# A change to a kernel

A Trainium2 kernel in raw Bass for eight cores. Each change is traced through the code before it is run; then its result is given, and at the end why.

## The inputs

From the reference program:

~~~python
D_MODEL = 1024
BATCH = 1
SEQ = 2048
DEPTH = 1
N_MEM = 256
GLA_HEADS = 4
GLA_DK = D_MODEL // 16
GLA_DV = D_MODEL // 8
GLA_RANK = 16
GLA_GATE_NORM = 16.0
GLA_CHUNK = 64
SB_HEADS = 4
SB_DH = D_MODEL // 16
SB_BLOCK = 128
SB_GROUPS = 8
MEM_HEADS = 4
MEM_DH = D_MODEL // 16
GLA_QK_W = GLA_HEADS * GLA_DK
GLA_V_W = GLA_HEADS * GLA_DV
SB_W = SB_HEADS * SB_DH
MEM_W = MEM_HEADS * MEM_DH
D_MIX = GLA_V_W + SB_W + MEM_W
SPLIT_NAMES = ("gla_q", "gla_k", "gla_v", "gla_gate", "gla_alpha",
               "sb_q", "sb_k", "sb_v", "sb_gate", "mem_q", "mem_gate")
SPLIT_SIZES = (GLA_QK_W, GLA_QK_W, GLA_V_W, GLA_V_W, GLA_RANK,
               SB_W, SB_W, SB_W, SB_W, MEM_W, MEM_W)
D_IN = 3088
ALPHA = (2.0 * DEPTH) ** 0.25
BETA = (8.0 * DEPTH) ** -0.25
LN_EPS = 1e-5
RMS_EPS = 1e-6
kernel_name = "gla_stickbreaking_memxattn_deepnorm_hybrid"
_drawn_inputs = setup_inputs
def setup_inputs(seed: int = 0) -> dict:
    key = jax.random.key(seed)
    ks = jax.random.split(key, 10)
    x = jax.random.normal(ks[0], (BATCH, SEQ, D_MODEL), jnp.float32)
    mem = jax.random.normal(ks[1], (BATCH, N_MEM, D_MODEL), jnp.float32)
    col_scale = np.full((D_IN,), D_MODEL ** -0.5, np.float32)
    off = 0
    for name, n in zip(SPLIT_NAMES, SPLIT_SIZES):
        if name in ("gla_v", "sb_v"):
            col_scale[off:off + n] *= BETA
        off += n
    w_in = jax.random.normal(ks[2], (DEPTH, D_MODEL, D_IN), jnp.float32) * jnp.asarray(col_scale)
    w_alpha2 = jax.random.normal(ks[3], (DEPTH, GLA_RANK, GLA_QK_W), jnp.float32) * GLA_RANK ** -0.5
    b_alpha = 0.1 * jax.random.normal(ks[4], (DEPTH, GLA_QK_W), jnp.float32)
    gla_norm_w = 1.0 + 0.02 * jax.random.normal(ks[5], (DEPTH, GLA_DV), jnp.float32)
    mkv_scale = np.concatenate([np.full((MEM_W,), D_MODEL ** -0.5, np.float32),
                                np.full((MEM_W,), D_MODEL ** -0.5 * BETA, np.float32)])
    w_mem_kv = jax.random.normal(ks[6], (DEPTH, D_MODEL, 2 * MEM_W), jnp.float32) * jnp.asarray(mkv_scale)
    w_out = jax.random.normal(ks[7], (DEPTH, D_MIX, D_MODEL), jnp.float32) * (D_MIX ** -0.5 * BETA)
    ln_g = 1.0 + 0.02 * jax.random.normal(ks[8], (DEPTH, D_MODEL), jnp.float32)
    ln_b = 0.02 * jax.random.normal(ks[9], (DEPTH, D_MODEL), jnp.float32)
    return {"x": x, "mem": mem, "w_in": w_in, "w_alpha2": w_alpha2, "b_alpha": b_alpha,
            "gla_norm_w": gla_norm_w, "w_mem_kv": w_mem_kv, "w_out": w_out,
            "ln_g": ln_g, "ln_b": ln_b}
def setup_inputs(seed=0):
    import zlib
    import numpy as np
    out = dict(_drawn_inputs(seed))
    spreads = {}
    factors = {'mem': 6.657,
     'b_alpha': 6.255,
     'gla_norm_w': 43.02,
     'w_mem_kv': 5.744,
     'ln_g': 8.984,
     'ln_b': 8.555}
    for name, (base, spread) in spreads.items():
        noise = np.random.default_rng([zlib.crc32(name.encode()), seed]).standard_normal(out[name].shape)
        drawn = base * np.exp(spread * noise) if base else spread * noise
        out[name] = __import__('jax').numpy.asarray(drawn.astype(out[name].dtype))
    for name, factor in factors.items():
        out[name] = (out[name] * factor).astype(out[name].dtype)
    return out
~~~

## The kernel

This version passes the check below. Parts that the changes do not touch are left out, as marked.

~~~python
import concourse.bass as bass
from concourse import mybir
from concourse.alu_op_type import AluOpType as ALU
from contextlib import ExitStack
F32 = mybir.dt.float32
F32R = mybir.dt.float32r
I32 = mybir.dt.int32
AX = mybir.AxisListType
ACT = mybir.ActivationFunctionType
CORES = 8
P = 128
T = 2048
D = 1024
KC = D // P
OWN = T // CORES
TILES = OWN // P
NPAIR = T // OWN
NPRE = NPAIR - 1
BANK = 512
N_MEM = 256
GLA_H, DK, DV, RANK = 4, 64, 128, 16
SB_H, DH = 4, 64
MEM_H = 4
PAIRS = GLA_H // 2
W = PAIRS * P
MB = N_MEM // P
HW = SB_H * DH
# ... lines 28 to 40 left out
XQ = 4
GATE_COLS = [GG, GG + 2 * P, SG, MG]
X_OWN = 2
HALF, LO_ROW, BIAS_ROW = P // 2, 2 * RANK, 3 * RANK
STACK = HALF + BIAS_ROW + 1
W_EARLY = (GLA_H, GLA_H + 1)
RAW = KC // 2 * VKA
def load_table(nc, table):
    nc.scalar.add_instruction(mybir.InstLoadActFuncSet(name=nc.get_next_instruction_name(), ins=[], outs=[],
# ... lines 50 to 56 stand in the diff
    MEM = 0
    unit_at = {name: n for n, name in enumerate(UNITS)}
    item_at = {name: n for n, name in enumerate(ITEMS)}
    place = {"ga": "x1", "gk": "va", "gq": "vb", "mq": "x1", "sq": "va", "gv0": "wk", "km": "vb", "vm": "x1", "wk": "wk"}
    reader = {"wk": "gv0", "mq": "ga", "sq": "gk", "km": "gq", "vm": "mq", "wvka0": "sq", "wvka1": "km", "next": "vm"}
    dram = {"mem": ins["memT"].rearrange("p k t -> p (k t)"), "next": ins["xT"][0].rearrange("p k t -> p (k t)"),
            "km": ins["w_mem"][0], "vm": ins["w_mem"][1], "wk": ins["w_k"]}
# ... lines 64 to 69 left out
    with ExitStack() as ctx:
        sb = lambda n, s, d=F32: ctx.enter_context(nc.sbuf_tensor(n, s, d))
        sem = lambda n: ctx.enter_context(nc.semaphore(n))
        ga_raw = sb("ga_raw", [P, KC * RANK + PAIRS])
        mem_words = [sb(f"mem_words_{part}", [P, MEM_H * OWN + 2 * N_MEM], F32R) for part in ("hi", "lo")]
# ... lines 75 to 81 left out
        w2 = sb("w2", [2 * RANK, GLA_H * DK])
        b2 = ga_raw[:, KC * RANK:]
        logit, soft = o_sb[:, 0:PAIRS, :], o_sb[:, PAIRS:2 * PAIRS, :]
# ... lines 85 to 99 left out
        x_loaded, x_rounded, x_split = [sem(f"own_x_loaded{q}") for q in range(XQ)], sem("own_x_rounded"), sem("own_x_split")
# ... lines 101 to 103 left out
        made = sem("constants_made")
# ... lines 105 to 108 left out
        logit_ready, logit_taken, abs_taken, soft_exp, log_done, la_done, summed = (sem(n) for n in (
            "own_logit_ready", "logit_taken", "abs_taken", "soft_exp", "log_done", "own_la_done", "summed"))
        g_copied, diffs, abs_done, fac_done, m_done = (sem(n) for n in (
# ... lines 112 to 158 left out
        def x_quarter(q, *xs):
            ks = slice(q * KC // XQ, (q + 1) * KC // XQ)
# ... lines 161 to 171 left out
        def _(sp):
            for q in range(XQ):
                sp.dma_start(quarter_raw(q), ins["x_gk"][q]).then_inc(x_loaded[q], 16)
            sp.dma_start(ga_raw[:, :], ins["w_ga"]).then_inc(ga_loaded, 16)
            sp.dma_start(w2[:, :], ins["w_alpha2"]).then_inc(dec_loaded, 16)
            for n in range(2):
                sp.dma_start(parts(f"gq{n}")[0], dram[f"gq{n}"]).then_inc(loaded[2] if n else gq0_loaded, 16)
            for n, name in list(enumerate(LOADS))[RS:]:
                if n == RS:
                    sp.wait_ge(x_split, XQ)
                    sp.wait_ge(*split_done(f"gk{XQ - 1}"))
                elif LOADS[n - RS] == "gq":
                    sp.wait_ge(*split_done("gq1"))
                elif LOADS[n - RS] != "gk":
                    sp.wait_ge(*split_done(LOADS[n - RS]))
                sp.dma_start(raw_of(n)[:, 0:dram[name].shape[-1]], dram[name]).then_inc(loaded[n % RS], 16)
        @block.gpsimd
        def _(pool):
            nc.gpsimd.memset(places("ga")[0][:, 0:KC * P].bitcast(F32), 0.0).then_inc(pads_set, 1)
            pool.wait_ge(pads_set, 1)
            for pad in mq_pad:
                for half in range(2):
                    rows = slice((1 - half) * DH, (2 - half) * DH)
                    nc.gpsimd.memset(pad[rows, half::2, :].bitcast(F32), 0.0).then_inc(pads_set, 1)
# ... lines 196 to 203 stand in the diff
                                    pattern=[[-1, P]], channel_multiplier=1).then_inc(made, 1)
            nc.gpsimd.memset(level_mask[:, :, :], 1.0).then_inc(mask_step, 1)
            nc.gpsimd.memset(spread, 0.0).then_inc(spread_set, 1)
            for l, c in enumerate(LEVELS):
                for n, (base, sign) in enumerate(((0, 1), (c - 1, -1))):
                    view = level_mask[:, l, :].rearrange("p (b r) -> p b r", r=c)
                    pool.wait_ge(mask_step, 1 + 2 * l + n)
                    nc.gpsimd.affine_select(out=view, in_=view, compare_op=ALU.is_ge, fill=0.0, base=base,
                                            pattern=[[-2 * c * sign, P // (2 * c)], [0, c]],
                                            channel_multiplier=sign).then_inc(mask_step, 1)
# ... lines 214 to 220 stand in the diff
            def round_item(name):
                if name == "ga":
                    act.wait_ge(pads_set, 1)
# ... lines 224 to 233 left out
                raw, hi, _ = parts(name)
                nc.scalar.activation(hi, raw, ACT.Copy).then_inc(rounded, 1)
            def take(name):
# ... lines 237 to 251 left out
                else:
                    to = q_both if name == "sq" else mq_pad[0]
                    for half in range(2):
                        rows = slice(half * DH, (half + 1) * DH)
# ... lines 256 to 265 left out
            def take_g(s):
                act.wait_ge(summed, PAIRS * (s + 1))
                nc.scalar.activation(fac[:, s, FROM_START, :].rearrange("p (a t) -> p a t", t=P),
                                     gsum[:, :, s * P:(s + 1) * P], ACT.Copy, scale=1.0 / GATE_NORM).then_inc(g_copied, 1)
# ... lines 270 to 288 left out
            def spread_queries(s, b):
# ... lines 290 to 294 left out
                for l, c in list(enumerate(LEVELS))[2 * b:2 * b + 2]:
                    for half in range(2):
                        rows = slice(half * DK, (half + 1) * DK)
# ... lines 298 to 347 left out
        def _(dve):
            def split_item(name):
                dve.wait_ge(rounded, item_at[name] + 1)
                raw, hi, lo = parts(name)
                nc.vector.tensor_tensor(lo, raw, hi.bitcast(F32), ALU.subtract).then_inc(split, 1)
            def take(name):
# ... lines 354 to 358 left out
                if name in ("sq", "mq"):
                    hi, lo = (q_both, q_both) if name == "sq" else mq_pad
                    for half in range(2):
                        rows = slice(half * DH, (half + 1) * DH)
# ... lines 363 to 374 left out
            def maxima(s):
# ... lines 376 to 379 left out
                nc.vector.tensor_scalar(top[:, s, :], top[:, s, :], -SCALE, None, ALU.mult).then_inc(top_done, 1)
            def take_memory(s):
# ... lines 382 to 385 left out
                nc.vector.tensor_tensor(mem_out[:, s, :].rearrange("p (h d) -> p h d", d=DH),
                                        mo_ps[:, s, :].rearrange("p (h d) -> p h d", d=DH),
                                        inverse[:, s, :].rearrange("p (h a) -> p h a", a=1).to_broadcast([P, MEM_H, DH]),
                                        ALU.mult).then_inc(mo_read, 1)
# ... lines 390 to 392 left out
            def multiply(s):
                dve.wait_ge(fac_done, s + 1)
                dve.wait_ge(*taken("gq"))
                for l, c in enumerate(LEVELS):
                    view = blocks(fac[:, s, l, :], c)
                    nc.vector.tensor_tensor(view, roles(s, c), view, ALU.mult)
                if s == 0:
                    nc.vector.tensor_tensor(fac[:, s, TO_END, :], qk[:, s, 0:W], fac[:, s, TO_END, :], ALU.mult)
                    nc.vector.tensor_copy(end_decay[:, :], fac[:, s, FROM_START, :].rearrange(
# ... lines 402 to 408 stand in the diff
                    if l:
                        dve.wait_ge(overlaid, s * (NL + 1) + l)
                    dve.wait_ge(*((lev_ready, 4 * s + l // 2 + 1) if l < NL else (kq_ready, s + 1)))
                    if l == NL:
                        ins_ = nc.vector.copy_predicated(
                            att[:, s], ident[:, :].bitcast(I32).rearrange("p (h t) -> p h t", h=1).to_broadcast([P, GLA_H, P]),
# ... lines 415 to 423 left out
            for q in range(XQ):
                dve.wait_ge(x_rounded, q + 1)
                (hi, lo), raw = x_quarter(q, x_hi, x_lo)
                nc.vector.tensor_tensor(lo, raw, hi.bitcast(F32), ALU.subtract).then_inc(x_split, 1)
# ... lines 428 to 440 left out
            nc.vector.scalar_tensor_tensor(soft[:, :, :], logit[:, :, :], 0.0, soft[:, :, :], ALU.min, ALU.subtract
                                           ).then_inc(la_done, 1)
            dve.wait_ge(la_done, 1)
            dve.wait_ge(unit_set, 1)
            for s in range(TILES):
                for a in range(PAIRS):
                    cols = slice(s * P, (s + 1) * P)
# ... lines 448 to 474 left out
        def _(pe):
            def run(name, *between):
# ... lines 477 to 497 left out
                elif name == "gk":
                    for q in range(XQ):
                        pe.wait_ge(x_split, q + 1)
# ... lines 501 to 536 left out
            def scores(s):
# ... lines 538 to 540 left out
                for h in range(MEM_H):
                    out_ = wide_ps[:, h // 2, h % 2 * N_MEM:(h % 2 + 1) * N_MEM]
                    q = [m[:, h, s * P:(s + 1) * P] for m in mq_pad]
                    for n, (a, b) in enumerate(three_passes(*q, km[0][:, h // 2, :], km[1][:, h // 2, :])):
                        last = nc.tensor.matmul(out_, a, b, start=(n == 0), stop=(n == 2))
# ... lines 546 to 552 stand in the diff
                last.then_inc(pt_ready, 1)
            def memory_output(s):
                pe.wait_ge(pt_done, s + 1)
# ... lines 556 to 573 left out
            def keys_queries(s):
                if s:
                    pe.wait_ge(overlaid, s * (NL + 1))
                for odd in range(2):
                    if odd:
                        pe.wait_ge(even_done, s + 1)
                    for h in range(odd, GLA_H, 2):
                        rows, a = head_rows(h), h // 2
                        last = nc.tensor.matmul(kq_ps[:, h * P:(h + 1) * P], qk[rows, s, a * P:(a + 1) * P],
# ... lines 583 to 589 stand in the diff
                last.then_inc(turned, 1)
            run("gk")
            run("ga")
# ... lines 593 to 606 left out
def stick_prefix(nc, ins, x_hi, x_lo, x_raw, wk, wvka, q_both, v_ps, kt_ps, ident, k_all, ga_all, o_sb, gate, w2_raw, w2, low_0, k_ps):
    NUNIT = NPAIR * SB_H
    SIG, PROD = 2, 3
# ... lines 610 to 615 left out
    with ExitStack() as ctx:
        sb = lambda n, s, d=F32: ctx.enter_context(nc.sbuf_tensor(n, s, d))
        ps = lambda n, s: ctx.enter_context(nc.psum_tensor(n, s, F32))
        sem = lambda n: ctx.enter_context(nc.semaphore(n))
# ... lines 620 to 625 left out
        wT = [sb(f"wT_{part}", [P, 2, 2, TILES, P], F32R) for part in ("hi", "lo")]
# ... lines 627 to 630 left out
        x_rounded, x_split = sem("pre_x_rounded"), sem("pre_x_split")
# ... lines 632 to 643 left out
        QUARTERS = SB_H
# ... lines 645 to 649 left out
        def quarter(j, h):
            ks = slice(h * KC // QUARTERS, (h + 1) * KC // QUARTERS)
# ... lines 652 to 685 left out
        def _(pool):
# ... lines 687 to 690 left out
            for n in range(SB_H):
                pool.wait_ge(sig_done, n + 1)
                for t in range(TILES):
                    for buf, fill in ((beta, 0.0), (keep, 1.0)):
                        part = buf[:, n % SIG, t, :]
# ... lines 696 to 700 left out
        def _(act):
            def round_x(j, h):
# ... lines 703 to 705 left out
                raw, hi, _ = quarter(j, h)
# ... lines 707 to 890 left out
        def _(pe):
# ... lines 892 to 958 left out
            def weighted_sum(n):
# ... lines 960 to 963 left out
                for i in range(2):
                    for part in range(2):
                        last = nc.tensor.matmul(ob[:, h, :], v_both[:, j % 2, i, h, :, :].rearrange("p b d -> p (b d)"),
# ... lines 967 to 969 left out
                                                skip_group_check=True)
# ... lines 971 to 985 left out
            for n in range(NUNIT):
# ... lines 987 to 996 left out
                if 1 <= j < LAST and h == 0:
                    pe.wait_ge(x_split, QUARTERS * j)
# ... lines 999 to 1006 left out
                run(todo, half, len(todo))
                if n:
# ... lines 1009 to 1015 stand in the diff
        sem = lambda n: ctx.enter_context(nc.semaphore(n))
        X_AT = lambda p: (NPRE + len(GATE_COLS) + 1 + p) % 2
        K_READ = 2 * D // (2 * HW)
        x_raw = [x_words[:, X_AT(n), 0:2 * D].rearrange("p (i d) -> p i d", d=D) for n in range(2)]
        own_hi, own_lo = x_hi[:, X_OWN], x_lo[:, X_OWN]
# ... lines 1021 to 1036 stand in the diff
        x_loaded = [sem(f"xn_loaded{s}") for s in range(2)]
        low_set, low_turned, low_rounded, low_copied, low_done = (sem(n) for n in (
            "low_set", "low_turned", "low_rounded", "low_copied", "low_done"))
        rounded_set, la_rounded, la_split = sem("rounded_set"), sem("la_rounded"), sem("la_split")
        logit_ready, abs_done, exp_done, ln_done, la_done = (sem(n) for n in (
            "logit_ready", "abs_done", "sp_exp_done", "ln_done", "la_done"))
# ... lines 1043 to 1049 stand in the diff
        v1_ready, v1_taken = sem("v1_ready"), sem("v1_taken")
        mem_turned, ahead_gated, ahead_rounded = (sem(n) for n in ("mem_turned", "ahead_gated", "ahead_rounded"))
        mem_ps = mt[:, 6:8, :].rearrange("p k c -> p (k c)").rearrange("p (a t) -> p a t", t=P)
        v1_ps = s_ps[:, :, :].rearrange("p a c -> p (a c)").rearrange("p (i c) -> p i c", i=TILES)
        block = ctx.enter_context(nc.Block())
        def low_columns(b):
            cols = slice((b - 1) * BANK, min(b * BANK, NPRE * OWN - BANK))
            return cols, mt[0:RANK].rearrange("p k c -> p (k c)")[:, cols]
        @block.sync
        def _(sp):
            for p in range(NPRE):
                if p >= 2:
                    sp.wait_ge(x_split, 2 * (p - 1))
                if p:
                    sp.dma_start(x_raw[p % 2], ins["x_pre"][p]).then_inc(x_loaded[p % 2], 16)
                with nc.allow_non_contiguous_dma(reason="128 weights, once"):
# ... lines 1066 to 1080 stand in the diff
                pool.wait_ge(low_rounded, b)
                if b > 1:
                    pool.wait_ge(low_copied, b - 1)
                cols, _ = low_columns(b)
                nc.gpsimd.tensor_copy(low_t[HALF:HALF + RANK, cols], low_t[0:RANK, cols].bitcast(F32)).then_inc(low_copied, 1)
            pool.wait_ge(low_copied, KC // 2 - 1)
        @block.scalar
        def _(act):
            def softplus(p):
# ... lines 1090 to 1096 stand in the diff
                act.wait_ge(abs_done, p + 1)
                nc.scalar.activation(view, view, ACT.Exp, scale=-1.0).then_inc(exp_done, 1)
                act.wait_ge(exp_done, p + 1)
                nc.scalar.activation(view, view, ACT.Ln, bias=1.0).then_inc(ln_done, 1)
            def round_la(p):
                act.wait_ge(la_done, p + 1)
                if p >= 2:
                    act.wait_ge(cum_ready, 2 * (p - 1) + 1)
                nc.scalar.activation(la_parts[0][:, p % 2], la[:, p % 2], ACT.Copy).then_inc(la_rounded, 1)
            def decays(p, i):
                act.wait_ge(cum_ready, 2 * p + 2 - i)
                if p >= 2 and i:
                    act.wait_ge(kd_split, p - 1)
                nc.scalar.activation(dec[:, p % 2, i, :], cum[:, 0:W], ACT.Exp, scale=1.0 / GATE_NORM).then_inc(dec_done, 1)
            def round_kd(p):
                act.wait_ge(kd_done, p + 1)
                if p >= 2:
                    act.wait_ge(m_done, p - 1)
                nc.scalar.activation(kd_hi[:, p % 2], dec[:, p % 2], ACT.Copy).then_inc(kd_rounded, 1)
            def round_x(p, i):
                if i == 0:
                    act.wait_ge(x_loaded[p % 2], (p + 1) // 2 * 16)
                if p >= 2 and i == 0:
                    act.wait_ge(m_done, p - 1)
                nc.scalar.activation(x_hi[:, p % 2, i], x_raw[p % 2][:, i], ACT.Copy).then_inc(x_rounded, 1)
# ... lines 1122 to 1124 left out
            for b in range(1, KC // 2):
                act.wait_ge(low_turned, b)
                cols, turned = low_columns(b)
                nc.scalar.activation(low_t[0:RANK, cols], turned, ACT.Copy).then_inc(low_rounded, 1)
# ... lines 1129 to 1141 left out
            for p in range(1, NPRE):
# ... lines 1143 to 1151 left out
                if p + 3 < NPRE:
                    softplus(p + 3)
                if p == NPRE - 3:
# ... lines 1155 to 1167 stand in the diff
                dve.wait_ge(low_rounded, b)
                cols, turned = low_columns(b)
                nc.vector.tensor_tensor(low_t[LO_ROW:LO_ROW + RANK, cols], turned, low_t[0:RANK, cols].bitcast(F32), ALU.subtract
                                        ).then_inc(low_done, 1)
            def log_decay(p):
                dve.wait_ge(ln_done, p + 1)
                s = p % 2
                nc.vector.scalar_tensor_tensor(la[:, s].rearrange("p i c -> p (i c)"), logit[s][:, :], 0.0,
                                               soft[:, s].rearrange("p i c -> p (i c)"), ALU.min, ALU.subtract).then_inc(la_done, 1)
            def split_la(p):
                dve.wait_ge(la_rounded, p + 1)
                nc.vector.tensor_tensor(la_parts[1][:, p % 2], la[:, p % 2], la_parts[0][:, p % 2].bitcast(F32), ALU.subtract
                                        ).then_inc(la_split, 1)
            def decay_keys(p):
                dve.wait_ge(dec_done, 2 * p + 2)
                nc.vector.tensor_tensor(dec[:, p % 2], dec[:, p % 2], k_all[:, p], ALU.mult).then_inc(kd_done, 1)
# ... lines 1184 to 1187 left out
            def split_x(p, i):
                if p:
                    dve.wait_ge(x_rounded, 2 * (p - 1) + i + 1)
                nc.vector.tensor_tensor(x_lo[:, p % 2, i], x_raw[p % 2][:, i], x_hi[:, p % 2, i].bitcast(F32), ALU.subtract
                                        ).then_inc(x_split, 1)
            def gate_ahead(first, parts):
                view = gate[:, :, first:first + 2, :]
# ... lines 1195 to 1200 stand in the diff
            for b in range(1, KC // 2):
                split_low(b)
            dve.wait_ge(mem_turned, 1)
            gate_ahead(GLA_H + 2, mem_ps.rearrange("p (s c) t -> p s c t", s=TILES))
# ... lines 1205 to 1216 left out
            dve.wait_ge(v1_ready, 1)
            nc.vector.tensor_copy(gv[:, :, 2 * P:4 * P], v1_ps).then_inc(v1_taken, 1)
            log_decay(3)
            for p in range(1, NPRE):
# ... lines 1221 to 1228 left out
                if p + 3 < NPRE:
                    log_decay(p + 3)
                if p == NPRE - 3:
# ... lines 1232 to 1250 stand in the diff
                for n in range(4, 2 * NPRE):
                    cols, turned = low_columns(n // 4)
                    last = nc.tensor.transpose(turned[:, n % 4 * P:(n % 4 + 1) * P], ga_all[:, n // 2, n % 2, :], ident[:])
                    if n % 4 == 3 or n == 2 * NPRE - 1:
                        last.then_inc(low_turned, 1)
            def logits(p):
                if p >= 2:
                    pe.wait_ge(low_done, p // 2)
                    pe.wait_ge(low_copied, p // 2)
                    pe.wait_ge(la_done, p - 1)
# ... lines 1261 to 1266 left out
            def sums(p, i):
                pe.wait_ge(la_split, p + 1)
                if p == 0 and i:
                    pe.wait_ge(rounded_set, 2)
# ... lines 1271 to 1276 left out
                for n, (a, b) in enumerate(ops):
                    last = nc.tensor.matmul(cum[:, 0:W], a[:, :], b, start=(p == 0 and i == 1 and n == 0), stop=(n == len(ops) - 1),
                                            skip_group_check=True)
                last.then_inc(cum_ready, 1)
            def outer(p, i, ks):
                pe.wait_ge(x_split, 2 * p + i + 1)
                pe.wait_ge(kd_split, p + 1)
                for k in ks:
# ... lines 1285 to 1288 left out
                    cols = slice(k * P, (k + 1) * P)
                    ops = three_passes(x_hi[:, p % 2, i, cols], x_lo[:, p % 2, i, cols], kd_hi[:, p % 2, i, :], kd_lo[:, p % 2, i, :])
                    for n, (x, kd) in enumerate(ops):
# ... lines 1292 to 1298 stand in the diff
                    cols = slice(k * 2 * P, (k + 1) * 2 * P)
                    for n, (w, x) in enumerate(three_passes(wv1[0][:, cols], wv1[1][:, cols], own_hi[:, k], own_lo[:, k])):
                        last = nc.tensor.matmul(v1_ps[:, i, :], x[:, i * P:(i + 1) * P], w,
                                                start=(k == 0 and n == 0), stop=(k == KC - 1 and n == 2))
                if i and k == KC - 1:
                    last.then_inc(v1_ready, 1)
# ... lines 1305 to 1324 left out
            for p in range(1, NPRE):
# ... lines 1326 to 1331 left out
                    sums(p + 1, 0)
                outer(p, 0, range(first + KC // 2, KC))
# ... lines 1334 to 1351 stand in the diff
    g = fac[:, n, FROM_START, :]
    for l, c in enumerate(LEVELS):
        gm = g.rearrange("p (n h c) -> p n h c", h=2, c=c)[:, :, 0:1, c - 1:c].rearrange("p n a b -> p n (a b)")
        view = lambda ap: ap.rearrange("p (n c) -> p n c", c=2 * c)
        engine.tensor_tensor(view(fac[:, n, l, :]), view(g), gm.to_broadcast([P, W // (2 * c), 2 * c]), ALU.subtract)
# ... lines 1357 to 1363 stand in the diff
    EARLY = len(W_EARLY)
# ... lines 1365 to 1378 stand in the diff
        mixed = o_sb[:, :, :].rearrange("p h t -> p (h t)").rearrange("p (s c) -> p s c", s=TILES)
        eps = sb("eps", [P, 2])
        g_hi, g_lo = own_parts(x_hi), own_parts(x_lo)
# ... lines 1382 to 1384 left out
        y = x_own
# ... lines 1386 to 1391 left out
        w_rounded, w_split = sem("wo_rounded"), sem("wo_split")
# ... lines 1393 to 1400 left out
        HALVES = slice(0, D // 2), slice(D // 2, D)
        def split_weights(engine, k):
            hi, lo = w_parts(k)
# ... lines 1404 to 1407 left out
        def _(pool):
            pool.wait_ge(scaled, 1)
            nc.gpsimd.tensor_tensor(y[:, 0, :], y[:, 0, :], ln_c[:, :], ALU.add).then_inc(shifted, 1)
        @block.scalar
        def _(act):
            def round_w(first, end):
                for k in W_ORDER[first:end]:
                    nc.scalar.activation(w_parts(k)[0], w_raw[:, k, :], ACT.Copy).then_inc(w_rounded, 1)
            def root_mean_square(s):
# ... lines 1417 to 1422 left out
                nc.scalar.activation(rms[:, s, :], square_sum[:, s, :], ACT.Ln, bias=eps[:, 0:1], scale=1.0 / DV).then_inc(mean_ln, 1)
# ... lines 1424 to 1453 left out
        def _(dve):
# ... lines 1455 to 1493 left out
            def residual(s, c):
                dve.wait_ge(y_ready, 2 * s + c + 1)
                cols = HALVES[c]
# ... lines 1497 to 1528 left out
        def _(pe):
# ... lines 1530 to 1535 left out
            def attend(s):
                if s:
                    pe.wait_ge(st_done, 1)
                for h in (0, 2, 1, 3):
                    rows, a = head_rows(h), h // 2
# ... lines 1541 to 1554 left out
            def project(s, c, k):
                n = W_ORDER.index(k)
                if s == 0 and c == 0 and n >= EARLY:
                    pe.wait_ge(w_split, n - EARLY + 1)
# ... lines 1559 to 1577 left out
SHAPES = {
    "x_gk": (XQ, P, D), "xT": (NPRE, P, KC, OWN), "memT": (P, KC, N_MEM), "x_pre": (NPRE, P, 2, D), "x_own": (P, TILES, D),
    "w_own": (len(D_COLS), P, 2 * D), "w_gate": (len(GATE_COLS), P, 2 * D), "w_mem": (2, P, 2 * D), "w_gv": (2, P, 2 * D), "w_ga": (P, KC * RANK + PAIRS),
    "w_k": (P, 2 * D), "w_vka": (2, P, KC // 2 * VKA), "w_decay": (STACK, GLA_H * DK), "w_alpha2": (2 * RANK, GLA_H * DK),
    "gla_norm_w": (1, DV), "w_out": (P, KC, D), "ln_g": (1, D), "ln_b": (1, D),
}
def hybrid_layer(nc, ins, out):
    with ExitStack() as ctx:
# ... lines 1586 to 1592 stand in the diff
        gate = sb("gate", [P, TILES, KC, P])
        gv = sb("gv", [P, TILES, GLA_H * DV])
        qs = sb("qs", [P, TILES, W])
        att = sb("att", [P, TILES, GLA_H, P])
        kd, end_decay = sb("kd", [P, W]), sb("end_decay", [P, PAIRS])
        mem_out = sb("mem_out", [P, TILES, HW])
        o_sb = sb("o_sb", [P, SB_H, OWN])
        state = sb("state", [P, TILES, PAIRS, DV])
        k_all, ga_all = sb("k_all", [P, NPRE, 2, HW]), sb("ga_all", [P, NPRE, 2, RANK])
        x_raw = sb("x_raw", [P, 2, RAW])
        x_hi, x_lo = two(ctx, "x", [P, X_OWN + 1, KC, OWN])
        wk = two(ctx, "wk", [P, 2, KC, P])
        middle = ctx.enter_context(ExitStack())
        k_ps = middle.enter_context(nc.psum_tensor("k_ps", [P, BANK], F32))
        with ExitStack() as first:
# ... lines 1608 to 1625 stand in the diff
    hybrid_layer(nc, ins, out)
    return nc
def lay_out(inputs):
# ... lines 1629 to 1631 left out
    rows = lambda w: w.reshape(KC, P, -1).transpose(1, 0, 2)
    chunks = lambda w: w.reshape(KC, P, 2, P).transpose(1, 2, 0, 3).reshape(P, 2 * D)
    cols = lambda at, n: w_in[:, at:at + n]
# ... lines 1635 to 1671 left out
~~~

## The check

Each version is built for the chip and then run in the instruction-level simulator with its race detector on. The run must end, and the outputs must be finite and agree with the reference within bounds. A version can fail by a data race, a semaphore race, a deadlock, NaN or inf, wrong values, a read of memory that it has not written, or a refusal by the build. The simulator fills memory that was never written with NaN and refuses most reads of bytes that still belong to an earlier tile.

## Change 1, to the kernel above

~~~diff
--- before.py
+++ after.py
@@ -50,7 +50,7 @@
                                                        act_func_set_id=table))
 def three_passes(hi, lo, x_hi, x_lo):
     return ((hi, x_hi), (hi, x_lo), (lo, x_hi))
-def project_own(nc, ins, ident, later, ones, x_hi, x_lo, x_raw, wk, wvka, q_both, gate, gv, qs, att, kd, end_decay, mem_out, o_sb, state, scratch, units_ps, k_ps):
+def project_own(nc, ins, ident, later, x_hi, x_lo, x_raw, wk, wvka, q_both, gate, gv, qs, att, kd, end_decay, mem_out, o_sb, state, scratch, units_ps, k_ps):
     UNITS = ["gk", "ga", "gq", "mq", "sq", "gv0", "km", "vm", "sv", "sk"]
     ITEMS = ["gk0", "gk1", "gk2", "gk3", "ga", "gq0", "gq1", "mq", "sq", "gv0", "mem", "km", "vm", "wvka0", "wvka1", "wk", "next"]
     PIECES = {"gk": XQ, "gq": 2}
@@ -196,8 +196,7 @@
             pool.wait_ge(pads_set, 5)
             nc.gpsimd.memset(ident[:], 0.0).then_inc(made, 1)
             nc.gpsimd.memset(later[:], 1.0).then_inc(made, 1)
-            nc.gpsimd.memset(ones[:], 1.0).then_inc(made, 1)
-            pool.wait_ge(made, 3)
+            pool.wait_ge(made, 2)
             nc.gpsimd.affine_select(out=ident[:], in_=ident[:], compare_op=ALU.not_equal, fill=1.0, base=0,
                                     pattern=[[-1, P]], channel_multiplier=1).then_inc(made, 1)
             nc.gpsimd.affine_select(out=later[:], in_=later[:], compare_op=ALU.is_gt, fill=0.0, base=0,
@@ -214,7 +213,7 @@
             nc.gpsimd.memset(att[:, :, :, :], 0.0).then_inc(att_set, 1)
             pool.wait_ge(att_set, 1)
             pool.wait_ge(mask_step, 1 + 2 * NL)
-            pool.wait_ge(made, 5)
+            pool.wait_ge(made, 4)
         @block.scalar
         def _(act):
             load_table(nc, EXP_LN_SET)
@@ -402,7 +401,7 @@
                         "p (a t) -> p a t", t=P)[:, :, P - 1:P].rearrange("p a b -> p (a b)"))
                 nc.vector.tensor_tensor(qs[:, s, :], qk[:, s, W:2 * W], fac[:, s, FROM_START, :], ALU.mult).then_inc(m_done, 1)
             def overlay(s, first, end):
-                dve.wait_ge(made, 5)
+                dve.wait_ge(made, 4)
                 dve.wait_ge(att_set, 1)
                 dve.wait_ge(mask_step, 1 + 2 * NL)
                 for l in range(first, end):
@@ -546,7 +545,7 @@
                 last.then_inc(s_ready, 1)
             def turn_probs(s):
                 pe.wait_ge(exp_done, s + 1)
-                pe.wait_ge(made, 5)
+                pe.wait_ge(made, 4)
                 for j in range(MEM_H * MB):
                     last = nc.tensor.transpose(wide_ps[:, j // 4, j % 4 * P:(j % 4 + 1) * P],
                                                probs[:, s, j // MB, j % MB * P:(j % MB + 1) * P], ident[:])
@@ -583,7 +582,7 @@
                                                 qk[rows, s, W + a * P:W + (a + 1) * P], start=True, stop=True)
                     last.then_inc(kq_ready if odd else even_done, 1)
             def turn_keys():
-                pe.wait_ge(made, 5)
+                pe.wait_ge(made, 4)
                 pe.wait_ge(m_done, 1)
                 for a in range(PAIRS):
                     last = nc.tensor.transpose(kd_ps[:, a * P:(a + 1) * P], fac[:, 0, TO_END, a * P:(a + 1) * P], ident[:])
@@ -1009,7 +1008,7 @@
                     weighted_sum(n - 1)
             first_logits()
             weighted_sum(NUNIT - 1)
-def gla_prefix(nc, ins, x_hi, x_lo, x_words, wk, k_all, ga_all, ident, later, ones, w2, low_0, k_ps, state, gate, gv, mem_out, o_sb, w_raw, loads):
+def gla_prefix(nc, ins, x_hi, x_lo, x_words, wk, k_all, ga_all, ident, later, w2, low_0, k_ps, state, gate, gv, mem_out, o_sb, w_raw, w_early, loads):
     with ExitStack() as ctx:
         sb = lambda n, s, d=F32: ctx.enter_context(nc.sbuf_tensor(n, s, d))
         ps = lambda n, s: ctx.enter_context(nc.psum_tensor(n, s, F32))
@@ -1021,16 +1020,21 @@
         g_hi, g_lo = own_parts(x_hi), own_parts(x_lo)
         by_token = lambda x: x[:, 0:2].rearrange("p s k t -> p s (k t)").rearrange("p s (i d) -> p s i d", d=D)
         wv1 = [w[:, :, :, :].rearrange("p a k c -> p (a k c)") for w in wk]
-        mt_sb, wv_b = x_words[:, X_AT(NPRE - 1), 0:2 * D].rearrange("p (k c) -> p k c", c=W), x_words[:, X_AT(NPRE), 0:2 * D]
-        wv_raw = (k_all[:, 0:K_READ].rearrange("p n i c -> p (n i c)"), wv_b)
+        wv_raw = k_all[:, 0:K_READ].rearrange("p n i c -> p (n i c)")
         x_hi, x_lo = by_token(x_hi), by_token(x_lo)
-        low_t = sb("low_t", [STACK, NPRE * OWN - BANK], F32R)
+        low_words = sb("low_words", [P, NPRE * OWN - BANK], F32R)
+        low_t = low_words[0:STACK]
+        pair_of = lambda x: x.rearrange("p (s i c) -> p s i c", s=2, c=W)
         soft = sb("soft", [P, 2, 2, W])
-        la = sb("la", [P, 2, 2, W])
-        la_parts = [sb(f"la_{part}", [P, 2, 2, W], F32R) for part in ("hi", "lo")]
+        la = soft
+        la_parts = [pair_of(w_early[0][:, n]) for n in range(2)]
+        wv0 = [x[:, (NPRE - 2) % 2].rearrange("p i d -> p (i d)") for x in (x_hi, x_lo)]
         later_r, up_to_r = sb("later_r", [P, P], F32R), sb("up_to_r", [P, P], F32R)
         dec = sb("dec", [P, 2, 2, W])
         kd_hi, kd_lo = (sb(f"kd_{part}", [P, 2, 2, W], F32R) for part in ("hi", "lo"))
+        mt_hi = sb("mt_hi", [P, KC // 2, 2, W], F32R)
+        mt_lo = [*(x[:, (NPRE - 2) % 2] for x in (kd_hi, kd_lo)),
+                 *(low_words[:, n * BANK:(n + 1) * BANK].rearrange("p (k c) -> p k c", c=W) for n in range(2))]
         cum, s_ps, mt = ps("cum", [P, BANK]), ps("s_ps", [P, PAIRS, 2 * DV]), ps("mt", [P, KC, W])
         logit = [k_ps, ps("logit", [P, BANK])]
         wv_loaded = sem("wv_loaded")
@@ -1043,7 +1047,7 @@
         cum_ready, dec_done, kd_done, kd_rounded, kd_split = (sem(n) for n in (
             "cum_ready", "dec_done", "kd_done", "kd_rounded", "kd_split"))
         x_rounded, x_split, m_done = sem("xn_rounded"), sem("xn_split"), sem("gm_done")
-        mt_taken = [sem("mt_taken_act"), sem("mt_taken_dve")]
+        mt_rounded, mt_split = sem("mt_rounded"), sem("mt_split")
         later_loaded = sem("later_loaded")
         w_rounded, w_split = sem("wo_early_rounded"), sem("wo_early_split")
         s_ready, s_done = sem("gs_ready"), sem("gs_done")
@@ -1066,15 +1070,12 @@
                     for place, src in loads[p:p + 1] if p < NPRE - 1 else loads[p:]:
                         sp.dma_start(place, src).then_inc(later_loaded, 16)
             sp.wait_ge(kd_done, K_READ)
-            sp.dma_start(wv_raw[0], ins["w_gv"][0]).then_inc(wv_loaded, 16)
-            sp.wait_ge(x_split, 2 * (NPRE - 1))
-            sp.dma_start(wv_raw[1], ins["w_gv"][1]).then_inc(wv_loaded, 16)
+            sp.dma_start(wv_raw, ins["w_gv"][0]).then_inc(wv_loaded, 16)
             sp.wait_ge(later_loaded, 16 * len(loads))
         @block.gpsimd
         def _(pool):
             nc.gpsimd.memset(low_t[:, :].bitcast(F32), 1.0).then_inc(low_set, 1)
             nc.gpsimd.tensor_copy(later_r[:, :], later[:, :]).then_inc(rounded_set, 1)
-            nc.gpsimd.tensor_tensor(up_to_r[:, :], ones[:, :], later[:, :], ALU.subtract).then_inc(rounded_set, 1)
             pool.wait_ge(low_set, 1)
             pool.wait_ge(rounded_set, 2)
             for b in range(1, KC // 2):
@@ -1090,7 +1091,7 @@
                 if p:
                     act.wait_ge(logit_ready, p)
                 if p >= 2:
-                    act.wait_ge(la_done, p - 1)
+                    act.wait_ge(la_split, p - 1)
                 s = p % 2
                 view = soft[:, s].rearrange("p i c -> p (i c)")
                 nc.scalar.activation(view, logit[s][:, :], ACT.Abs).then_inc(abs_done, 1)
@@ -1155,13 +1156,16 @@
                     act.wait_ge(ahead_gated, 2)
                     act.wait_ge(v1_ready, 1)
                     nc.scalar.activation(g_hi[:, :, GLA_H:KC], gate[:, :, GLA_H:KC], ACT.Copy).then_inc(ahead_rounded, 1)
+            act.wait_ge(wv_loaded, 16)
+            act.wait_ge(m_done, NPRE - 1)
+            nc.scalar.activation(wv0[0], wv_raw, ACT.Copy).then_inc(w_rounded, 1)
             act.wait_ge(later_loaded, 16 * len(loads))
-            act.wait_ge(v1_ready, 1)
+            act.wait_ge(cum_ready, 2 * NPRE)
             for n, k in enumerate(W_EARLY):
-                nc.scalar.activation(early_parts(wk)[0][:, n], w_raw[:, k], ACT.Copy).then_inc(w_rounded, 1)
-            act.wait_ge(m_done, NPRE)
-            for b in range(0, KC // 2, 2):
-                nc.scalar.activation(mt_sb[:, 2 * b:2 * b + 2, :], mt[:, 2 * b:2 * b + 2, :], ACT.Copy).then_inc(mt_taken[0], 1)
+                nc.scalar.activation(w_early[0][:, n], w_raw[:, k], ACT.Copy).then_inc(w_rounded, 1)
+            for b in range(KC // 2):
+                act.wait_ge(m_done, NPRE + b)
+                nc.scalar.activation(mt_hi[:, b], mt[:, 2 * b:2 * b + 2, :], ACT.Copy).then_inc(mt_rounded, 1)
         @block.vector
         def _(dve):
             def split_low(b):
@@ -1195,6 +1199,7 @@
                 for s in range(TILES):
                     last = nc.vector.tensor_tensor(view[:, s], parts[:, s], view[:, s], ALU.mult)
                 last.then_inc(ahead_gated, 1)
+            nc.vector.tensor_scalar(up_to_r[:, :], later[:, :], -1.0, 1.0, ALU.mult, ALU.add).then_inc(rounded_set, 1)
             split_x(0, 0)
             log_decay(0)
             split_la(0)
@@ -1232,19 +1237,22 @@
                     dve.wait_ge(ahead_rounded, 1)
                     nc.vector.tensor_tensor(g_lo[:, :, GLA_H:KC], gate[:, :, GLA_H:KC], g_hi[:, :, GLA_H:KC].bitcast(F32),
                                             ALU.subtract)
+            dve.wait_ge(w_rounded, 1)
+            nc.vector.tensor_tensor(wv0[1], wv_raw, wv0[0].bitcast(F32), ALU.subtract).then_inc(w_split, 1)
             for n, k in enumerate(W_EARLY):
-                dve.wait_ge(w_rounded, n + 1)
-                hi, lo = early_parts(wk)
+                dve.wait_ge(w_rounded, n + 2)
+                hi, lo = w_early
                 nc.vector.tensor_tensor(lo[:, n], w_raw[:, k], hi[:, n].bitcast(F32), ALU.subtract).then_inc(w_split, 1)
-            dve.wait_ge(m_done, NPRE)
-            for b in range(1, KC // 2, 2):
-                nc.vector.tensor_copy(mt_sb[:, 2 * b:2 * b + 2, :], mt[:, 2 * b:2 * b + 2, :]).then_inc(mt_taken[1], 1)
+            for b in range(KC // 2):
+                dve.wait_ge(mt_rounded, b + 1)
+                nc.vector.tensor_tensor(mt_lo[b], mt[:, 2 * b:2 * b + 2, :], mt_hi[:, b].bitcast(F32), ALU.subtract
+                                        ).then_inc(mt_split, 1)
             dve.wait_ge(s_ready, 1)
             for half in range(2):
                 rows = slice(half * DK, (half + 1) * DK)
                 nc.vector.tensor_copy(state[rows, 0, :, :], s_ps[rows, :, half * DV:(half + 1) * DV]).then_inc(s_done, 1)
             dve.wait_ge(s_done, 2)
-            dve.wait_ge(w_split, len(W_EARLY))
+            dve.wait_ge(w_split, len(W_EARLY) + 1)
         @block.tensor
         def _(pe):
             def turn_low():
@@ -1292,7 +1300,9 @@
                         last = nc.tensor.matmul(mt[:, k, :], x, kd, start=(p == 0 and i == 0 and k % 2 == 0 and n == 0),
                                                 stop=(p == NPRE - 1 and i == 1 and k % 2 == 1 and n == 2),
                                                 skip_group_check=True)
-                if i and KC - 1 in ks:
+                    if p == NPRE - 1 and i and k % 2:
+                        last.then_inc(m_done, 1)
+                if p < NPRE - 1 and i and KC - 1 in ks:
                     last.then_inc(m_done, 1)
             def own_values(i, ks=range(KC)):
                 for k in ks:
@@ -1334,18 +1344,18 @@
                 if p + 3 < NPRE:
                     logits(p + 3)
                 outer(p, 1, range(KC))
-            pe.wait_ge(wv_loaded, 32)
+            pe.wait_ge(w_split, 1)
             pe.wait_ge(v1_taken, 1)
-            for a in range(PAIRS):
-                rows = slice(a * P, (a + 1) * P)
-                for k in range(KC):
-                    if a == 0 and k % 2 == 0:
-                        pe.wait_ge(mt_taken[k // 2 % 2], k // 4 + 1)
-                    last = nc.tensor.matmul(s_ps[:, a, :], mt_sb[:, k, rows], wv_raw[a][:, k * 2 * DV:(k + 1) * 2 * DV],
-                                            start=(k == 0), stop=(k == KC - 1))
+            for k in range(KC):
+                if k % 2 == 0:
+                    pe.wait_ge(mt_split, k // 2 + 1)
+                for a, words in enumerate((wv0, wv1)):
+                    rows = slice(a * P, (a + 1) * P)
+                    cols = [w[:, k * 2 * DV:(k + 1) * 2 * DV] for w in words]
+                    for n, (m, w) in enumerate(three_passes(mt_hi[:, k // 2, k % 2, rows], mt_lo[k // 2][:, k % 2, rows], *cols)):
+                        last = nc.tensor.matmul(s_ps[:, a, :], m, w, start=(k == 0 and a == 0 and n == 0),
+                                                stop=(k == KC - 1 and a == 1 and n == 2), skip_group_check=True)
             last.then_inc(s_ready, 1)
-def early_parts(wk):
-    return [w[:, :, :, :].rearrange("p a k c -> p (a k c)").rearrange("p (n d) -> p n d", d=D) for w in wk]
 def own_parts(x):
     return x[:, X_OWN].rearrange("p k t -> p (k t)").rearrange("p (s k t) -> p s k t", s=TILES, t=P)
 def subtract_references(engine, fac, n):
@@ -1357,7 +1367,7 @@
     view = lambda ap: ap.rearrange("p (n c) -> p n c", c=P)
     return engine.tensor_tensor(view(fac[:, n, TO_END, :]), view(g), view(g)[:, :, P - 1:P].to_broadcast([P, PAIRS, P]),
                                    ALU.subtract)
-def finish_own(nc, ident, gate, gv, qs, att, kd, end_decay, o_sb, state, x_hi, x_lo, wk, w_raw, x_own, nw, ln_w, ln_c, out):
+def finish_own(nc, ident, gate, gv, qs, att, kd, end_decay, o_sb, state, x_hi, x_lo, wk, w_raw, w_early, x_own, nw, ln_w, ln_c, out):
     AHEAD = range(GLA_H, KC)
     BEHIND = range(GLA_H)
     W_ORDER = [*AHEAD, *BEHIND]
@@ -1365,14 +1375,15 @@
     with ExitStack() as ctx:
         sb = lambda n, s, d=F32: ctx.enter_context(nc.sbuf_tensor(n, s, d))
         sem = lambda n: ctx.enter_context(nc.semaphore(n))
-        hi_place = sb("wo_hi", [P, KC - EARLY, D], F32R)
+        last_place = sb("wo_hi", [P, KC - EARLY - GLA_H, D], F32R)
+        hi_places = [*(w[:, :, :, :].rearrange("p a k c -> p (a k c)").rearrange("p (n d) -> p n d", d=D) for w in wk), last_place]
         lo_places = [x[:, 0:2].rearrange("p s k t -> p (s k t)").rearrange("p (n d) -> p n d", d=D) for x in (x_hi, x_lo)]
         def w_parts(k):
             n = W_ORDER.index(k)
             if n < EARLY:
-                return [w[:, n] for w in early_parts(wk)]
+                return [w[:, n] for w in w_early]
             n -= EARLY
-            return hi_place[:, n], lo_places[n // GLA_H][:, n % GLA_H]
+            return hi_places[n // 2][:, n % 2], lo_places[n // GLA_H][:, n % GLA_H]
         square_sum = sb("square_sum", [P, TILES, GLA_H])
         rms = sb("rms", [P, TILES, GLA_H])
         newton = sb("newton", [P, 2, TILES, 2 * GLA_H])
@@ -1586,7 +1597,7 @@
         tensor = lambda c, n, s, d=F32: c.enter_context(nc.sbuf_tensor(n, s, d))
         two = lambda c, n, s: [tensor(c, f"{n}_{part}", s, F32R) for part in ("hi", "lo")]
         sb = lambda n, s: tensor(ctx, n, s)
-        ident, later, ones = sb("ident", [P, P]), sb("later", [P, P]), sb("ones", [P, P])
+        ident, later = sb("ident", [P, P]), sb("later", [P, P])
         w2_raw = sb("w2_raw", [STACK, GLA_H * DK])
         w2_parts = ctx.enter_context(nc.sbuf_tensor("w2_parts", [STACK, GLA_H * DK], F32R))
         low_0 = ctx.enter_context(nc.sbuf_tensor("low_0", [STACK, BANK], F32R))
@@ -1608,18 +1619,19 @@
             wvka = two(first, "wvka", [P, KC, VKA])
             q_both = first.enter_context(nc.sbuf_tensor("q_both", [P, SB_H, OWN], F32R))
             v_ps, kt_ps = (first.enter_context(nc.psum_tensor(n, [P, BANK], F32)) for n in ("v_ps", "kt_ps"))
-            project_own(nc, ins, ident, later, ones, x_hi, x_lo, x_raw, wk, wvka, q_both, gate, gv, qs, att, kd, end_decay, mem_out, o_sb, state, k_all, (v_ps, kt_ps), k_ps)
+            project_own(nc, ins, ident, later, x_hi, x_lo, x_raw, wk, wvka, q_both, gate, gv, qs, att, kd, end_decay, mem_out, o_sb, state, k_all, (v_ps, kt_ps), k_ps)
             stick_prefix(nc, ins, x_hi, x_lo, x_raw, wk, wvka, q_both, v_ps, kt_ps, ident, k_all, ga_all, o_sb, gate, w2_raw, w2_parts, low_0, k_ps)
         w_raw, x_own = sb("wo_raw", [P, KC, D]), sb("x_own", [P, TILES, D])
         nw, ln_w, ln_c = sb("nw", [P, 1]), sb("ln_w", [P, D]), sb("ln_c", [P, D])
+        w_early = two(ctx, "w_early", [P, len(W_EARLY), D])
         quarter = KC // 4
         loads = [(x_own[:, :, :], ins["x_own"]),
                  *((w_raw[:, k:k + quarter], ins["w_out"][:, k:k + quarter]) for k in (4, 6, 0, 2)),
                  (nw[:, :], ins["gla_norm_w"].rearrange("o (p a) -> p (o a)", a=1)),
                  (ln_w[:, :], ins["ln_g"][0].partition_broadcast(P)), (ln_c[:, :], ins["ln_b"][0].partition_broadcast(P))]
-        gla_prefix(nc, ins, x_hi, x_lo, x_raw, wk, k_all, ga_all, ident, later, ones, w2_parts, low_0, k_ps, state, gate, gv, mem_out, o_sb, w_raw, loads)
+        gla_prefix(nc, ins, x_hi, x_lo, x_raw, wk, k_all, ga_all, ident, later, w2_parts, low_0, k_ps, state, gate, gv, mem_out, o_sb, w_raw, w_early, loads)
         middle.close()
-        finish_own(nc, ident, gate, gv, qs, att, kd, end_decay, o_sb, state, x_hi, x_lo, wk, w_raw, x_own, nw, ln_w, ln_c, out)
+        finish_own(nc, ident, gate, gv, qs, att, kd, end_decay, o_sb, state, x_hi, x_lo, wk, w_raw, w_early, x_own, nw, ln_w, ln_c, out)
 def build_program(nc):
     ins = {name: nc.dram_tensor(f"in_{name}", shape, F32, kind="ExternalInput").ap() for name, shape in SHAPES.items()}
     out = nc.dram_tensor("out", (TILES, P, D), F32, kind="ExternalOutput").ap()
~~~

### Trace

1. The hunks, in order.
   - `project_own` drops `ones`. `made` now totals 4, with waits 3→2 and 5→4.
   - `gla_prefix` takes `w_early` and drops `ones`, `la`, `mt_sb` and the second weight load.
   - `low_t` becomes a view of `low_words`, and `la` becomes `soft`.
   - `la_parts` moves into `w_early[0]`, and `wv0` into x slot 1. `mt_hi` is new. `mt_lo` lies in kd slot 1 and `low_words`.
   - `mt_taken` becomes `mt_rounded`/`mt_split`.
   - `up_to_r` moves from Pool to Vector.
   - `softplus` waits on `la_split`.
   - `m_done` gains four increments in the last pair.
   - The state product becomes three F32R passes.
   - `finish_own` places its rounded weights in `w_early`, `wk` and a smaller `wo_hi`.
   - `hybrid_layer` allocates `w_early`.

2. `made`: the memsets of `ident` and `later` give 2, and the two selects give 4. Every printed wait at 5 became 4. The inner wait `pool.wait_ge(made, 2)` precedes both selects. The counts agree.

3. `up_to_r`: can the Tensor engine read it early? Vector computes `later * -1 + 1`, which is `ones - later` for values 0 and 1, with a legal F32R output in SBUF. `rounded_set` now rises once from Pool and once from Vector, in either order. The printed waits are both at 2, the total, so neither can be met by a partial set. Vector issues it before any wait, so Pool cannot block on it. The first sum is i=1, because `start` requires p=0 and i=1, and it waits for 2. This closes.

4. `la = soft`: `log_decay(p)` overwrites `soft[:, s]` in place, element for element. The later readers are `round_la(p)` and `split_la(p)`. The next writer is `softplus(p+2)`, which waits `la_split >= p+1`, and that split itself follows `la_rounded`. For p=2 the wait is 1, and for p=6 it is 5, covering pair 4. No access is left open.

5. Does that stronger wait form a cycle? In loop trip p, `softplus(p+3)` needs `la_split >= p+2`. It already needed `logit_ready` p+3, and Tensor issues `logits(p+3)` after `sums(p+1, 0)`, which waits `la_split >= p+2`. The old code therefore already had that dependence for p=1..3. The placement of `softplus(2)` and `softplus(3)` lies in left-out lines; nothing printed contradicts the same order.

6. `la_parts`: `w_early[0][:, n]` is 1024 words, and `pair_of` gives [P,2,2,256]. Slot reuse keeps its `cum_ready` wait. The final overwrite by `w_raw` rounding waits `cum_ready >= 2 * NPRE` = 14, the 7·2 sums, so Tensor's reads are over. Vector's last read came before `la_split` 7, which those sums waited for. Ordered.

7. `wv0`: (7-2)%2 = 1, the slot of pair 5. `m_done` reaches 6 after pairs 0..5, and ACT waits for 6 before writing. Pair 6 uses slot 0. `own_hi` and `g_hi` use slot 2. The raw load into `k_all[:, 0:4]` waits `kd_done >= 4`, and ACT waits `wv_loaded >= 16`. Vector's low part follows `w_rounded` 1. The shapes are all 2048 words. `x_hi` is already rebound by token when `wv0` is formed.

8. `m_done`, last pair: i=1 and k=1,3,5,7 give 7,8,9,10. ACT waits `NPRE + b` = 7..10. The condition `p < NPRE - 1` keeps the old increment out. Does a read of bank b collide with Tensor? Two k of 256 floats fill one bank, and the inc is on the odd k's third pass with stop, so Tensor has moved on to bank b+1. Vector reads bank b after `mt_rounded >= b+1`, while ACT goes to bank b+1. No shared bank is touched at once.

9. `mt_lo`: b=0,1 write kd slot 1, whose last reader is `outer(5, ...)`, finished at `m_done` 6. b=2,3 write `low_words` columns 0:512 and 512:1024. The last reader of `low_words` as a whole is the last `logits`, earlier on Tensor's queue than the matmul raising `m_done` 7, and the Trainium skill's TensorE page says matmuls complete in program order. Pool's copies precede those logits through `low_copied`. The residual takes one PSUM input and one SBUF input, which is legal on Vector.

10. `wv1`: who writes `wk` with the second head pair? Its filling lies in left-out lines, but `own_values` uses those words to make `gv[:, :, 2 * P:4 * P]`, hence they are the pair-1 value weights. The removed rounding into `wk` no longer destroys them, so its `v1_ready` wait is not needed there.

11. State accumulation: `s_ps` is 2·256 floats, one bank, with two groups interleaved. One `start` at k=0, a=0, n=0 clears the bank's bits. The first a=1 product then finds clear bits and overwrites, and later ones add. The Trainium skill's PSUM page lists this idiom for disjoint columns. `v1_taken` guards the alias `v1_ps`. Each `mt_split >= k//2+1` also implies `mt_hi`, and `w_split >= 1` implies both `wv0` parts. The dropped low-by-low product is small.

12. End order: ACT waits `wv_loaded`, `m_done` 6, `later_loaded` and `cum_ready` 14, none depending on its own later work. `w_rounded` is 1,2,3, Vector waits 1, then n+2 = 2,3, and its final `w_split` is 3. SP needs only `kd_done` and the loads. No cycle.

13. `finish_own`: for n=0..5, `hi_places[n // 2][:, n % 2]` gives wk hi, wk lo and `wo_hi` of 8-2-4 = 2 chunks. `lo_places[n // 4]` is unchanged. The early chunks come from `w_early`. The block boundary ends reads of `wk`.

14. Space, per partition, taking `VKA` as 528 (its line is left out, and `x_raw` needs at least 512).
    - The outer tensors are 130,464 bytes.
    - `w_raw`, `x_own`, `nw`, `ln_w` and `ln_c` bring 179,648, and `w_early` brings 196,032.
    - `low_words` 5120, `soft` 4096, the two masks 1024, `dec` 4096, kd 8192 and `mt_hi` 8192 bring 226,752.
    - The old total is 214,976, already above the 212,992 left after the DMA scratch in the Trainium skill's SBUF page, so this build does not hold back all of it. Under 229,376 there remain 2624 bytes. This fits if no scratch is reserved. The exact limit is not printed.

15. Weighing: no race, count or shape fault follows from the printed lines. The riskiest access is `mt_lo` and `wv0` over live slots, closed by `m_done` 6 and 7. The residual risk is the space limit, then the unseen start of the softplus order. A pass is the forecast.

Verdict before the run: it passes the check (chance of passing: 82 in 100).

### Result

The version passed the check.

## Why change 1 passed

A near version failed with a semaphore race:

~~~text
SemaphoreRace: Pool (I-3900) waits for semaphore $197 rounded_set >= 1, which can be met by Pool (I-3897) (incremented it to 1) and also by DVE (I-4078) (incremented it to 2): on hardware the wait may pass after either.
~~~

From that version to this one:

~~~diff
--- before.py
+++ after.py
@@ -1078,5 +1078,5 @@
             nc.gpsimd.tensor_copy(later_r[:, :], later[:, :]).then_inc(rounded_set, 1)
             pool.wait_ge(low_set, 1)
-            pool.wait_ge(rounded_set, 1)
+            pool.wait_ge(rounded_set, 2)
             for b in range(1, KC // 2):
                 pool.wait_ge(low_rounded, b)
~~~

The deciding place is `up_to_r`. The change moves its build from Pool to Vector, so `rounded_set` now gets one increment from each engine: Pool's `tensor_copy` into `later_r` and Vector's `tensor_scalar` into `up_to_r`. Nothing orders the two, and neither is ordered after the printed waits. Such a wait is sound only at their total, 2, because then both increments are needed and arrival order no longer matters. The passing version keeps `pool.wait_ge(rounded_set, 2)`, and Tensor's first sum also waits for 2.

The near version differs only in that Pool wait, set to 1. The message names the result: the wait "can be met by Pool (I-3897) (incremented it to 1) and also by DVE (I-4078) (incremented it to 2)". At 1, Pool may pass on either increment, so the wait does not show which write is finished. The message states this rule; the code supplies the two producers.

The reuse of storage holds on printed waits. ACT writes `wv0` over x slot 1 only after `m_done` 6, and the last pair raises `m_done` to 7, 8, 9 and 10 as each `mt` bank closes. `la_split` keeps `softplus` from overwriting the shared `soft`/`la` slot. One `start` serves both `s_ps` groups, on disjoint columns, an idiom the Trainium skill's PSUM page allows.

The trace in hindsight. Step 3 decided it: one increment from each engine and every printed wait at the total of 2, which is the exact property the near version loses. Steps 4 to 11 close the storage reuse and the accumulation; recounted, `m_done` 6 and 7 to 10, `cum_ready` 14 and `w_split` 3 agree with the code. Step 5 left the early `softplus` order to unprinted lines, and step 10 inferred the filling of `wk` from `own_values`. Step 14 guessed `VKA` as 528; its sums recount to 226,752 and 214,976 bytes. The pass settles that the kernel fits and that the early order does not deadlock in the simulator. The chip was not run.

To carry over. When one of several increments of a semaphore moves to another engine, check that every wait on it counts each increment that is ordered neither after that wait nor after the other increments it counts, since a smaller count can be met by either engine.
